# A change to a kernel

A Trainium2 kernel in Tile. Each change is traced through the code before it is run; then its result is given, and at the end why.

## The inputs

From the reference program:

~~~python
D_MODEL = 1024
BATCH = 1
SEQ = 512
DEPTH = 1
N_META = 16
RWKV_HEAD_DIM = 64
RWKV_HEADS = D_MODEL // RWKV_HEAD_DIM
RWKV_WIDTH = RWKV_HEADS * RWKV_HEAD_DIM
DECAY_LORA = 64
AAA_LORA = 64
GATE_LORA = 160
RWKV_LN_EPS = 64e-5
DIFF_HEAD_DIM = 64
DIFF_HEADS = D_MODEL // (2 * DIFF_HEAD_DIM)
DIFF_V_DIM = 2 * DIFF_HEAD_DIM
DIFF_QK_WIDTH = 2 * DIFF_HEADS * DIFF_HEAD_DIM
DIFF_V_WIDTH = DIFF_HEADS * DIFF_V_DIM
ROPE_THETA = 500000.0
ROPE_DIM = DIFF_HEAD_DIM // 4
D_FF = 4 * D_MODEL
N_BRANCH = 2
Q_BLOCK = 128
NORM_EPS = 1e-5
SUBLN_EPS = 1e-5
RWKV_COLS = 3 * RWKV_WIDTH + DECAY_LORA + AAA_LORA + GATE_LORA
DIFF_COLS = 2 * DIFF_QK_WIDTH + DIFF_V_WIDTH
GATE_COLS = N_BRANCH * D_MODEL
N_IN = RWKV_COLS + DIFF_COLS + GATE_COLS
kernel_name = "hybrid_rwkv7_diffattn_gated_block"
_first_inputs = setup_inputs
_narrow_inputs = setup_inputs
~~~

The reference program's inputs, by name, type and shape:

~~~text
x: float32 [1, 512, 1024]
meta_tokens: float32 [16, 1024]
norm_mix_w: float32 [1, 1024]
w_in: float32 [1, 1024, 8480]
rwkv_mu: float32 [1, 3360]
rwkv_w0: float32 [1, 1024]
rwkv_w2: float32 [1, 64, 1024]
rwkv_a0: float32 [1, 1024]
rwkv_a2: float32 [1, 64, 1024]
rwkv_g2: float32 [1, 160, 1024]
rwkv_k_k: float32 [1, 1024]
rwkv_k_a: float32 [1, 1024]
rwkv_r_k: float32 [1, 16, 64]
rwkv_ln_w: float32 [1, 1024]
rwkv_ln_b: float32 [1, 1024]
rwkv_w_o: float32 [1, 1024, 1024]
diff_lq1: float32 [1, 64]
diff_lk1: float32 [1, 64]
diff_lq2: float32 [1, 64]
diff_lk2: float32 [1, 64]
diff_subln_w: float32 [1, 128]
diff_w_o: float32 [1, 1024, 1024]
w_out: float32 [1, 1024, 1024]
norm_mlp_w: float32 [1, 1024]
mlp_w1: float32 [1, 1024, 4096]
mlp_w2: float32 [1, 4096, 1024]
final_norm_w: float32 [1024]
~~~

## The kernel

This version passes the check below. Parts that the changes do not touch are left out, as marked.

~~~python
import math
from contextlib import ExitStack
import numpy as np
import concourse.bass as bass
import concourse.tile as tile
from concourse import mybir
from concourse._compat import with_exitstack
F32 = mybir.dt.float32
F32R = mybir.dt.float32r
BF16 = mybir.dt.bfloat16
AF = mybir.ActivationFunctionType
ALU = mybir.AluOpType
AX = mybir.AxisListType
PSUM = bass.MemoryType.PSUM
DRAM = bass.MemoryType.DRAM
P = 128
D = 1024
NT = D // P
S = 512
M = 16
T = S + M
TH = T // 2
PT = 576
# ... lines 24 to 30 stand in the diff
C_Q = 3360
C_G = 6432
EXPC = math.exp(-0.5)
LAM0 = 0.8 - 0.6 * math.exp(-0.3 * 0)
NORM_EPS = 1e-5
GN_EPS = 64e-5
R_NM, R_MU, R_W0, R_A0, R_KK, R_KA, R_RK, R_LW, R_LB, R_NF, R_SUB = 0, 8, 35, 43, 51, 59, 67, 75, 83, 91, 99
NROW = 100
K_ID, K_STR, K_INC, K_BLK, K_ONE, K_CAU, K_RST, K_COS, K_SIN = 0, 128, 192, 256, 384, 512, 640, 640 + 576, 640 + 576 + 528
KN = K_SIN + 528
def constants():
# ... lines 42 to 52 left out
    ang = (np.arange(T, dtype=np.float32)[None] * inv.astype(np.float32)[:, None]).astype(np.float32)
    sgn = np.where((p % 16) < 8, -1.0, 1.0)[:, None]
    k[:, K_COS:K_COS + T] = np.cos(ang.astype(np.float64))[p % 8]
    k[:, K_SIN:K_SIN + T] = np.sin(ang.astype(np.float64))[p % 8] * sgn
    return k
DBG = {}
@with_exitstack
def hybrid_layer(ctx: ExitStack, tc: tile.TileContext, ins, out):
    nc = tc.nc
    def dbg(name, ap):
        if name in DBG:
            nc.sync.dma_start(out=DBG[name], in_=ap)
# ... lines 65 to 80 stand in the diff
        nc.scalar.activation(out=hi, in_=src, func=AF.Copy)
        (lo_eng or nc.vector).tensor_tensor(out=lo, in0=src, in1=hi.bitcast(F32), op=ALU.subtract)
    def mm(o, l, r, start, stop):
        nc.tensor.matmul(o, lhsT=l, rhs=r, start=start, stop=stop)
    def mm3(outs, l_hi, l_lo, r_hi, r_lo, start, stop):
        for ps, cs in outs:
            mm(ps, l_hi, r_hi[:, cs], start, False)
        for ps, cs in outs:
            mm(ps, l_hi, r_lo[:, cs], False, False)
        for ps, cs in outs:
            mm(ps, l_lo, r_hi[:, cs], False, stop)
    kc = const.tile([P, KN - 2 * T], F32, name="kc")
    nc.sync.dma_start(out=kc, in_=ins["consts"][:, 0:KN - 2 * T])
    ident = kc[:, K_ID:K_ID + P]
    m_str = kc[:, K_STR:K_STR + C]
    m_inc = kc[:, K_INC:K_INC + C]
    blk = kc[:, K_BLK:K_BLK + P]
    ones = kc[:, K_ONE:K_ONE + P]
    rst = kc[:, K_RST:K_RST + PT]
    eps = const.tile([P, 4], F32, name="eps")
    nc.vector.memset(eps[:, 2:3], 0.5)
    nc.vector.memset(eps[:, 3:4], -0.5 * EXPC)
    halfs = const.tile([P, 16], F32, name="halfs")
# ... lines 104 to 106 left out
    par = const.tile([P, NROW], F32, name="par")
    par2 = const.tile([P, NROW], F32, name="par2")
    lam = const.tile([P, 1], F32, name="lam")
    hstack = ExitStack()
    with tc.using_default_side("right"):
        hpool = hstack.enter_context(tc.tile_pool(name="hpool", bufs=1))
    h_hi = [hpool.tile([P, T], F32R, tag=f"hh{k}", name=f"hh{k}") for k in range(NT)]
    h_lo = [hpool.tile([P, T], F32R, tag=f"hl{k}", name=f"hl{k}") for k in range(NT)]
    def rms_scale(pool, src, n, sq):
        st = pool.tile([P, 2], F32, tag="st", name="st", bufs=4)
# ... lines 117 to 120 left out
    with tc.tile_pool(name="p0", bufs=2) as p0, tc.tile_pool(name="ps0", bufs=2, space=PSUM) as ps0:
# ... lines 122 to 165 left out
        nc.vector.tensor_scalar(out=lam, in0=lam, scalar1=LAM0, scalar2=None, op0=ALU.add)
        for t, n in [(t, P) for t in xt] + [(mt, M)]:
            sq = p0.tile([P, D], F32, tag="sq", name="sq")
            rs = rms_scale(p0, t, n, sq)
            nc.vector.tensor_scalar(out=t, in0=t, scalar1=rs, scalar2=None, op0=ALU.mult)
        pm = ps0.tile([P, NT, M], F32, tag="pm", name="pm", bufs=1)
        for j in range(NT):
            nc.tensor.transpose(out=pm[:, j, :], in_=mt[:, P * j:P * (j + 1)], identity=ident[0:M, 0:M])
        for j in range(NT):
            ps = ps0.tile([P, S], F32, tag="tp", name="tp")
            for i in range(4):
                nc.tensor.transpose(out=ps[:, P * i:P * (i + 1)], in_=xt[i][:, P * j:P * (j + 1)], identity=ident)
            w = par[:, R_NM + j:R_NM + j + 1]
# ... lines 179 to 193 stand in the diff
        nc.sync.dma_start(out=rope, in_=ins["consts"][:, K_COS:K_COS + 2 * T].rearrange("p (a t) -> p a t", a=2))
        cau = pa.tile([P, P], BF16, name="cau", bufs=1)
        nc.vector.tensor_copy(cau, kc[:, K_CAU:K_CAU + P])
# ... lines 197 to 206 stand in the diff
            qk = []
            for a in range(2):
                for h in range(2):
# ... lines 210 to 218 stand in the diff
                        proj_a(c0, x)
                    qk.append(x)
            xx = pa.tile([P, T], F32, tag="xx", name="xx", bufs=1)
            yy = pa.tile([P, T], F32, tag="yy", name="yy", bufs=1)
            for i, x in enumerate(qk):
                for s in range(2):
                    o = 32 * i + 16 * s
                    nc.sync.dma_start(out=xx[o:o + 16, :], in_=x[64 * s:64 * s + 16, :])
# ... lines 227 to 230 left out
            nc.vector.tensor_tensor(out=xx, in0=xx, in1=yy, op=ALU.add)
# ... lines 232 to 236 left out
            vs = []
# ... lines 238 to 251 left out
        def softmax(q, k, i, s):
# ... lines 253 to 259 left out
            rs = pa.tile([P, 2], F32, tag="rs", name="rs", bufs=4)
# ... lines 261 to 278 left out
        def attend(hd, q, k, v):
            vh, vl = v
            ops = bank_a("o", 1)
            for half in range(2):
# ... lines 283 to 315 left out
                for j in range(nb):
                    last = j == nb - 1
                    cs = slice(256 * j, 256 * j + (P if last else 256))
# ... lines 319 to 325 left out
            mm(pss, ones, osq, True, True)
            nc.scalar.activation(out=osq, in_=pss, func=AF.Sqrt, bias=eps[:, 0:1], scale=1.0 / P)
            rin = pa.tile([P, S], F32, tag="rin", name="rin", bufs=1)
            nc.vector.reciprocal(rin, osq)
            of = pa.tile([P, S], F32, tag="of", name="of", bufs=2)
            nc.vector.scalar_tensor_tensor(out=of, in0=ops, scalar=par2[:, R_SUB:R_SUB + 1], in1=rin, op0=ALU.mult, op1=ALU.mult)
            nc.sync.dma_start(out=od_d[:, hd, :], in_=of)
        ready = heads(0)
        for hp in range(4):
            now = ready
            for h in range(2):
                attend(2 * hp + h, *now[h])
# ... lines 338 to 343 stand in the diff
    th_d = dram.tile([P, 2 * NT, S], F32, name="th_d")
    with tc.tile_pool(name="pr", bufs=1) as pr_, tc.tile_pool(name="psr", bufs=2, space=PSUM) as psr:
        def bank_r(tag, bufs):
            return psr.tile([P, S], F32, tag=tag, name=tag, bufs=bufs)
        def pj():
            return bank_r("pj", 2)
        def sm():
            return bank_r("sm", 2)
        def py():
            return bank_r("py", 1)
        def gm():
            return bank_r("gm", 2)
# ... lines 356 to 373 stand in the diff
        proj_r(C_W, R_MU + 24, wa[:, OFF:PT])
        nc.scalar.activation(out=wa[0:64, OFF:PT], in_=wa[0:64, OFF:PT], func=AF.Tanh)
        for i in range(2):
            g = gs[:, i, :]
# ... lines 378 to 510 stand in the diff
            nc.vector.transpose(out=T1.rearrange("p u s -> p s u"), in_=Tm.rearrange("p t s -> p s t"))
            Td = pr_.tile([P, 32, 32], F32, tag="s4", name="Td", bufs=3)
            nc.vector.transpose(out=Td.rearrange("p u t -> p t u"), in_=Tm)
            for q in (1, 3, 0, 2):
                r = slice(32 * q, 32 * q + 32)
                o = 32 * (q % 2)
                nc.scalar.activation(out=TT[r, :, o:o + 32], in_=Td[r, 0:n, :], func=AF.Copy)
                if q % 2:
                    nc.gpsimd.memset(TT[r, :, 0:32], 0.0)
            for u0 in range(0, n, 6):
                us = range(u0, u0 + 6)
                pb = pr_.tile([P, 192], F32, tag="pb", name="pb", bufs=2)
                ps = gm()[:, 0:192]
                for h in range(2):
                    r = slice(64 * h, 64 * h + 32)
                    r2 = slice(64 * h + 32, 64 * h + 64)
                    for u in us:
                        mm(ps[r2, 32 * (u - u0):32 * (u - u0) + 32], N2u[r, u, :], T1[r, u, :], True, True)
                nc.scalar.activation(out=pb[32:64], in_=ps[32:64], func=AF.Copy)
                nc.vector.tensor_copy(pb[96:128], ps[96:128])
                ps = gm()[:, 0:192]
                for h in range(2):
                    r = slice(64 * h, 64 * h + 32)
                    r2 = slice(64 * h + 32, 64 * h + 64)
                    for u in us:
                        mm(ps[r, 32 * (u - u0):32 * (u - u0) + 32], pb[r2, 32 * (u - u0):32 * (u - u0) + 32], TT[r2, u, 32:64], True, True)
                pv = ps.rearrange("p (u t) -> p u t", t=32)
# ... lines 538 to 544 stand in the diff
            def values(c):
                t = pr_.tile([P, 2, 2, 2, C], F32, tag="suv", name="suv", bufs=3)
                pv = py()
                for pr in range(2):
# ... lines 549 to 566 stand in the diff
                for pr in range(2):
                    for h in range(2):
# ... lines 569 to 575 stand in the diff
                    pS = sm()
                    for h in range(2):
# ... lines 578 to 584 stand in the diff
                            nc.vector.scalar_tensor_tensor(out=nxt[r, 0, h, pr, :], in0=pS[r, C * pr:C * (pr + 1)], scalar=eC[r, pr, c:c + 1], in1=sd[r, pr, :], op0=ALU.mult, op1=ALU.add)
                if c > 0:
                    t0 = 64 * ((c - 1) % 2)
                    for h in range(2):
                        r = slice(64 * h, 64 * h + 64)
# ... lines 590 to 597 stand in the diff
            yv = Yg.rearrange("p r c h d -> p (r c h) d")
            mean = pr_.tile([P, 16], F32, tag="mean", name="mean")
# ... lines 600 to 609 stand in the diff
            for pr in range(2):
                ct = 2 * grp + pr
                ps = py()
                for i in range(4):
                    nc.tensor.transpose(out=ps[:, P * i:P * (i + 1)], in_=Yg[:, pr, i, :, :], identity=ident)
                yf = pr_.tile([P, S], F32, tag="yf", name="yf")
# ... lines 616 to 622 stand in the diff
                nc.sync.dma_start(out=g2t, in_=ins["rwkv_g2"][0, :, P * ct:P * (ct + 1)].rearrange("(a p) c -> p a c", a=2))
                ps = py()
                for a in range(2):
                    mm(ps, g2t[:, a, :], gs[:, a, :], a == 0, a == 1)
                nc.vector.tensor_tensor(out=yf, in0=ps, in1=yf, op=ALU.mult)
# ... lines 628 to 635 stand in the diff
            chain(G)
            old = G
        finish(3, old)
# ... lines 639 to 648 stand in the diff
    hstack.close()
# ... lines 650 to 656 stand in the diff
        po = ostack.enter_context(tc.tile_pool(name="po", bufs=1))
    od = []
    for k in range(NT):
        f = po.tile([P, S], F32, tag="f", name="f", bufs=1)
        nc.sync.dma_start(out=f, in_=od_d[:, k, :])
# ... lines 662 to 672 stand in the diff
        return pc_.tile([P, S], F32R, tag="x", name=name, bufs=48)
    def bank():
        return psc.tile([P, S], F32, tag="bk", name="bk", bufs=7)
    orr = []
    for k in range(NT):
        f = pc_.tile([P, S], F32, tag="rl", name="rl", bufs=4)
        nc.sync.dma_start(out=f, in_=or_d[:, k, :])
        hi, lo = slot(), slot()
        split_to(f, hi, lo)
# ... lines 682 to 688 stand in the diff
        t1 = pc_.tile([P, S], F32, tag="rl", name="rl", bufs=4)
        nc.sync.dma_start(out=t1, in_=th_d[:, NT + i, :])
        nc.vector.tensor_tensor(out=th, in0=th, in1=t1, op=ALU.add)
        hi, lo = slot(), slot()
        nc.scalar.activation(out=hi, in_=th, func=AF.Copy, scale=0.5)
        nc.vector.scalar_tensor_tensor(out=lo, in0=th, scalar=0.5, in1=hi.bitcast(F32), op0=ALU.mult, op1=ALU.subtract)
        mg.append((hi, lo))
    ostack.close()
    with tc.using_default_side("right"):
        pd = ctx.enter_context(tc.tile_pool(name="pd", bufs=1))
    res = []
    for i in range(4):
        t = pd.tile([P, D], F32, tag=f"res{i}", name=f"res{i}")
        nc.sync.dma_start(out=t, in_=ins["x"][0, P * i:P * (i + 1), :])
        res.append(t)
# ... lines 704 to 719 stand in the diff
        o = res[i][:, 512 * c:512 * (c + 1)]
        nc.vector.tensor_tensor(out=o, in0=ps, in1=o, op=ALU.add)
    moving(ins["w_out"][0], 0, NT, mg, add_res)
    for i in range(4):
        dbg(f"res{i}", res[i])
    hn = []
    for i in range(4):
        t = pd.tile([P, D], F32, tag="hn", name="hn", bufs=4)
        rs = rms_scale(pd, res[i], P, t)
        nc.vector.tensor_scalar(out=t, in0=res[i], scalar1=rs, scalar2=None, op0=ALU.mult)
        hn.append(t)
    h2 = []
    for j in range(NT):
        ps = bank()
        for i in range(4):
            nc.tensor.transpose(out=ps[:, P * i:P * (i + 1)], in_=hn[i][:, P * j:P * (j + 1)], identity=ident)
        w = par[:, R_NF + j:R_NF + j + 1]
        hi, lo = slot(), slot()
        nc.scalar.activation(out=hi, in_=ps, func=AF.Copy, scale=w)
        nc.vector.scalar_tensor_tensor(out=lo, in0=ps, scalar=w, in1=hi.bitcast(F32), op0=ALU.mult, op1=ALU.subtract)
        h2.append((hi, lo))
# ... lines 741 to 747 stand in the diff
            nc.scalar.activation(out=hi, in_=r, func=AF.Square)
            nc.vector.tensor_tensor(out=r, in0=r, in1=r, op=ALU.mult)
            nc.vector.tensor_tensor(out=lo, in0=r, in1=hi.bitcast(F32), op=ALU.subtract)
            hid.append((hi, lo))
        moving(ins["mlp_w2"][0], 16 * half, 16, hid, add_res)
    fw = pd.tile([P, D], F32, name="fw")
    nc.sync.dma_start(out=fw, in_=ins["final_norm_w"].partition_broadcast(P))
    for i in range(4):
        t = pd.tile([P, D], F32, tag="hn", name="hn", bufs=4)
        rs = rms_scale(pd, res[i], P, t)
        nc.vector.scalar_tensor_tensor(out=t, in0=res[i], scalar=rs, in1=fw, op0=ALU.mult, op1=ALU.mult)
        nc.sync.dma_start(out=out[0, P * i:P * (i + 1), :], in_=t)
_INS = ["x", "meta_tokens", "norm_mix_w", "w_in", "rwkv_mu", "rwkv_w0", "rwkv_w2", "rwkv_a0", "rwkv_a2", "rwkv_g2",
# ... lines 761 to 778 left out
~~~

## The check

Each version is built for the chip and then run in the instruction-level simulator with its race detector on. The run must end, and the outputs must be finite and agree with the reference within bounds. A version can fail by a data race, a semaphore race, a deadlock, NaN or inf, wrong values, a read of memory that it has not written, or a refusal by the build. The simulator fills memory that was never written with NaN and refuses most reads of bytes that still belong to an earlier tile. Tile gives a tile its slot at its first write; tiles of one tag take their slots in the order in which the code first writes them, while other ready work may be reordered; a deadlock over slots is found when the kernel is built. The race detector takes semaphore waits and drains, with what follows from them, as order. Queue order serves between TensorE's matmuls and transposes, except in the row-tile case below; on another engine it does not order a compute instruction's write after an earlier compute instruction's read, whatever the distance. It also counts as data races, when nothing orders them, two engines on one PSUM bank and 32-partition quadrant, reads included; two matmuls from different row tiles of one tiling mode into one bank and quadrant; and two Pool instructions in which different Q7 cores both read or both write the same 16 partitions, the cores being counted from each operand's start partition. A wait on an engine's compute instruction covers its earlier compute instructions. Most reads of SBUF or PSUM bytes last written under another tensor's name are refused, padding included.

## Change 1, to the kernel above

~~~diff
--- before.py
+++ after.py
@@ -24,7 +24,6 @@
 PH = PT // 2
 OFF = PT - T
 NC = 9
-NRAW = 3
 C = 64
 DFF = 4 * D
 C_W = 3072
@@ -65,16 +64,24 @@
     const = ctx.enter_context(tc.tile_pool(name="const", bufs=1))
     wpool = ctx.enter_context(tc.tile_pool(name="wpool", bufs=2))
     dram = ctx.enter_context(tc.tile_pool(name="dram", bufs=1, space=DRAM))
-    state = {"n": 0}
-    def load_raw(w, k0, nk, c0, ncol, pool=None, bufs=NRAW):
-        t = (pool or wpool).tile([P, nk * ncol], F32, tag="raw", name="raw", bufs=bufs)
+    wtiles = {}
+    def load_raw(w, k0, nk, c0, ncol, pool, tag, bufs):
+        t = pool.tile([P, nk * ncol], F32, tag=tag, name=tag, bufs=bufs)
         v = t.rearrange("p (k c) -> p k c", k=nk)
         nc.sync.dma_start(out=v, in_=w[k0 * P:(k0 + nk) * P, c0:c0 + ncol].rearrange("(k p) c -> p k c", p=P))
         return v
-    def split(src, pool=None, tag="w", lo_eng=None, bufs=2):
-        shape = list(src.shape)
-        hi = (pool or wpool).tile(shape, F32R, tag=tag + "hi", name=tag + "hi", bufs=bufs)
-        lo = (pool or wpool).tile(shape, F32R, tag=tag + "lo", name=tag + "lo", bufs=bufs)
+    def weights(w, k0, nk, c0, ncol, how=None, lo_eng=None):
+        pool, tag, per, nraw, nsp = how or wtiles["how"]
+        out = []
+        for k in range(0, nk, per):
+            hi, lo = split(load_raw(w, k0 + k, per, c0, ncol, pool, tag + "raw", nraw), pool, tag, lo_eng, nsp)
+            out += [(hi[:, i, :], lo[:, i, :]) for i in range(per)]
+        return out
+    def split(src, pool, tag, lo_eng=None, bufs=2):
+        n = math.prod(src.shape[1:])
+        hi, lo = (pool.tile([P, n], F32R, tag=tag + x, name=tag + x, bufs=bufs) for x in ("hi", "lo"))
+        if len(src.shape) == 3:
+            hi, lo = (x.rearrange("p (a b) -> p a b", b=src.shape[-1]) for x in (hi, lo))
         split_to(src, hi, lo, lo_eng)
         return hi, lo
     def split_to(src, hi, lo, lo_eng=None):
@@ -179,15 +186,13 @@
             for dst, src in ((slice(M, T), ps), (slice(0, M), pm[:, j, :])):
                 nc.scalar.activation(out=h_hi[j][:, dst], in_=src, func=AF.Copy, scale=w)
                 nc.vector.scalar_tensor_tensor(out=h_lo[j][:, dst], in0=src, scalar=w, in1=h_hi[j][:, dst].bitcast(F32), op0=ALU.mult, op1=ALU.subtract)
+    SMALL = (wpool, "w", 4, 3, 2)
     HALVES = (slice(0, TH), slice(TH, T))
-    def proj(ps, whi, wlo, c0, real, m=P):
-        outs = [(ps, slice(M, T))] if real else [(ps[:, i, 0:TH], HALVES[i]) for i in range(2)]
-        for k in range(NT):
-            mm3(outs, whi[:, k, c0:c0 + m], wlo[:, k, c0:c0 + m], h_hi[k], h_lo[k], k == 0, k == NT - 1)
     w_in = ins["w_in"][0]
     od_d = dram.tile([P, NT, S], F32, name="od_d")
     or_d = dram.tile([P, NT, S], F32, name="or_d")
-    with tc.tile_pool(name="pa", bufs=2) as pa, tc.tile_pool(name="psa", bufs=2, space=PSUM) as psa:
+    with tc.tile_pool(name="pa", bufs=2) as pa, tc.tile_pool(name="wa", bufs=1) as wa_pool, tc.tile_pool(name="psa", bufs=2, space=PSUM) as psa:
+        wtiles["how"] = (wa_pool, "w", 8, 3, 2)
         def bank_a(tag, bufs, shape=(P, S)):
             return psa.tile(list(shape), F32, tag=tag, name=tag, bufs=bufs)
         rope = pa.tile([P, 2, T], F32, name="rope", bufs=1)
@@ -197,10 +202,10 @@
         idb = pa.tile([P, P], BF16, name="idb", bufs=1)
         nc.vector.tensor_copy(idb, ident)
         def proj_a(c0, dst):
-            whi, wlo = split(load_raw(w_in, 0, NT, c0, P))
+            ws = weights(w_in, 0, NT, c0, P)
             outs = [(bank_a("pj", 3, (P, TH)), h) for h in HALVES]
             for k in range(NT):
-                mm3(outs, whi[:, k, :], wlo[:, k, :], h_hi[k], h_lo[k], k == 0, k == NT - 1)
+                mm3(outs, *ws[k], h_hi[k], h_lo[k], k == 0, k == NT - 1)
             for ps, cs in outs:
                 nc.scalar.activation(out=dst[:, cs], in_=ps, func=AF.Copy)
         def heads(hp):
@@ -210,9 +215,10 @@
                     c0 = C_Q + a * D + P * (2 * hp + h)
                     x = pa.tile([P, T], F32, tag="qk", name="qk", bufs=6)
                     if a == 0:
-                        whi, wlo = split(load_raw(w_in, 0, NT, c0, P))
+                        ws = weights(w_in, 0, NT, c0, P)
                         ps = bank_a("pj", 3)
-                        proj(ps, whi, wlo, 0, True)
+                        for k in range(NT):
+                            mm3([(ps, slice(M, T))], *ws[k], h_hi[k], h_lo[k], k == 0, k == NT - 1)
                         nc.gpsimd.memset(x[:, 0:M], 0.0)
                         nc.scalar.activation(out=x[:, M:T], in_=ps, func=AF.Copy, scale=0.125)
                     else:
@@ -338,6 +344,7 @@
             if hp < 3:
                 ready = heads(hp + 1)
     dbg("od", od_d)
+    wtiles["how"] = SMALL
     psf = ctx.enter_context(tc.tile_pool(name="psf", bufs=1, space=PSUM))
     with tc.using_default_side("right"):
         gpool = hstack.enter_context(tc.tile_pool(name="gpool", bufs=1))
@@ -356,18 +363,17 @@
         def cv(t):
             return t.rearrange("p (c t) -> p c t", t=C)
         def proj_r(c0, mc, dst, m=P):
-            whi, wlo = split(load_raw(w_in, 0, NT, c0, P))
-            pc = pr_.tile([P, T + 1], F32, tag="pc", name="pc", bufs=2)
-            pm = pr_.tile([P, T], F32, tag="pm", name="pm", bufs=2)
-            nc.gpsimd.memset(pc[:m, 0:1], 0.0)
+            ws = weights(w_in, 0, NT, c0, P)
+            sh = pr_.tile([P, T + 1], F32, tag="sh", name="sh", bufs=2)
+            nc.gpsimd.memset(sh[:m, 0:1], 0.0)
+            o = T - dst.shape[-1]
             for cs in HALVES:
                 ps = pj()[:, 0:TH]
                 for k in range(NT):
-                    mm3([(ps, cs)], whi[:, k, :], wlo[:, k, :], h_hi[k], h_lo[k], k == 0, k == NT - 1)
-                nc.scalar.activation(out=pc[:m, cs.start + 1:cs.stop + 1], in_=ps[:m], func=AF.Copy)
-                nc.scalar.activation(out=pm[:m, cs], in_=ps[:m], func=AF.Copy, scale=par2[:m, mc:mc + 1])
-            o = T - dst.shape[-1]
-            nc.vector.scalar_tensor_tensor(out=dst, in0=pc[:m, o:T], scalar=par[:m, mc:mc + 1], in1=pm[:m, o:T], op0=ALU.mult, op1=ALU.add)
+                    mm3([(ps, cs)], *ws[k], h_hi[k], h_lo[k], k == 0, k == NT - 1)
+                nc.scalar.activation(out=sh[:m, cs.start + 1:cs.stop + 1], in_=ps[:m], func=AF.Copy, scale=par[:m, mc:mc + 1])
+                a = max(cs.start, o)
+                nc.vector.scalar_tensor_tensor(out=dst[:, a - o:cs.stop - o], in0=ps[:m, a - cs.start:TH], scalar=par2[:m, mc:mc + 1], in1=sh[:m, a:cs.stop], op0=ALU.mult, op1=ALU.add)
         wa = pr_.tile([P, PT], F32, name="wa")
         gs = pr_.tile([80, 2, S], F32, name="gs")
         nc.vector.memset(wa[:, 0:OFF], 0.0)
@@ -378,133 +384,133 @@
             proj_r(C_W + P + 80 * i, R_MU + 25 + i, g, 80)
             nc.scalar.activation(out=g, in_=g, func=AF.Tanh, scale=0.5)
             nc.vector.tensor_scalar(out=g, in0=g, scalar1=0.5, scalar2=0.5, op0=ALU.mult, op1=ALU.add)
-        def prepare(grp):
-            G = {"k": [], "v": [], "r": [], "kk": [], "a": [], "e": []}
-            for pr in range(2):
-                ct = 2 * grp + pr
-                ks = pr_.tile([P, PT], F32, tag="ks", name="ks", bufs=2)
-                vs = pr_.tile([P, PT], F32, tag="vs", name="vs", bufs=3)
-                rs = pr_.tile([P, S], F32, tag="rsh", name="rsh", bufs=3)
-                nc.gpsimd.memset(ks[:, 0:OFF], 0.0)
-                nc.gpsimd.memset(vs[:, 0:OFF], 0.0)
-                for dst, a in ((ks[:, OFF:PT], 1), (rs, 0), (vs[:, OFF:PT], 2)):
-                    proj_r(a * D + P * ct, R_MU + 8 * a + ct, dst)
-                G["k"].append(ks)
-                G["v"].append(vs)
-                G["r"].append(rs)
-            E = G["E"] = pr_.tile([P, 2, NC, C + 1], F32, tag="E", name="E")
-            nc.gpsimd.memset(E[:, :, :, 0:1], 1.0)
-            for pr in range(2):
-                ct = 2 * grp + pr
-                ctc = slice(P * ct, P * (ct + 1))
-                def col(r, t=par):
-                    return t[:, r + ct:r + ct + 1]
-                ks = G["k"][pr]
-                kk = pr_.tile([P, PT], F32, tag="kk", name="kk", bufs=2)
-                nc.scalar.activation(out=kk, in_=ks, func=AF.Copy, scale=col(R_KK))
-                sq = pr_.tile([P, 640], F32, tag="tt", name="sq", bufs=2)[:, 0:PT]
-                nc.scalar.activation(out=sq, in_=kk, func=AF.Square)
-                ps = pj()
-                for b in range(5):
-                    t0 = min(P * b, PT - P)
-                    mm(ps[:, 2 * b:2 * b + 2], sq[:, t0:t0 + P], blk[:, 0:P:C], True, True)
-                nrm = pr_.tile([P, 5, 2], F32, tag="nrm", name="nrm", bufs=2)
-                nc.vector.tensor_scalar(out=nrm, in0=ps[:, 0:10].rearrange("p (a b) -> p a b", b=2), scalar1=1e-24, scalar2=None, op0=ALU.max)
-                nc.gpsimd.tensor_tensor(out=nrm, in0=nrm, in1=halfs[:, 0:10].rearrange("p (a b) -> p a b", b=2), op=ALU.pow)
-                nrb = pr_.tile([P, 640], F32, tag="tt", name="nrb", bufs=2).rearrange("p (a b c) -> p a b c", a=5, b=2)
-                nc.scalar.activation(out=nrb, in_=nrm.unsqueeze(3).to_broadcast((P, 5, 2, C)), func=AF.Copy)
-                pk = pj()
-                for b in range(4):
-                    mm(pk[:, P * b:P * (b + 1)], nrb[:, b, :, :], ident, True, True)
-                nc.vector.tensor_tensor(out=kk[:, 0:S], in0=pk, in1=kk[:, 0:S], op=ALU.mult)
-                pk = pj()
-                mm(pk[:, 0:C], nrb[64:128, 4, :, :], ident[64:128, 64:128], True, True)
-                nc.vector.tensor_tensor(out=kk[:, S:PT], in0=pk[:, 0:C], in1=kk[:, S:PT], op=ALU.mult)
-                w2t = pr_.tile([P, P], F32, tag="w2t", name="w2t", bufs=2)
-                nc.sync.dma_start(out=w2t[0:64, :], in_=ins["rwkv_w2"][0, :, ctc])
-                nc.sync.dma_start(out=w2t[64:128, :], in_=ins["rwkv_a2"][0, :, ctc])
-                def low_rank(r, dst, bias):
-                    for i in range(2):
-                        ps = pj()[:, 0:PH]
-                        mm(ps, w2t[r, :], wa[r, PH * i:PH * (i + 1)], True, True)
-                        nc.scalar.activation(out=dst[:, PH * i:PH * (i + 1)], in_=ps, func=AF.Tanh, scale=0.5, bias=bias)
-                av = pr_.tile([P, PT], F32, tag="av", name="av", bufs=2)
-                low_rank(slice(64, 128), av, col(R_A0, par2))
-                t = pr_.tile([P, 640], F32, tag="tt", name="t", bufs=2)[:, 0:PT]
-                nc.scalar.activation(out=t, in_=av, func=AF.Identity, scale=col(R_KA, par2), bias=col(R_KK, par2))
-                nc.vector.tensor_tensor(out=ks, in0=t, in1=ks, op=ALU.mult)
-                nc.scalar.activation(out=av, in_=av, func=AF.Identity, scale=0.5, bias=eps[:, 2:3])
-                nc.vector.tensor_tensor(out=av, in0=av, in1=kk, op=ALU.mult)
-                ld = pr_.tile([P, PT], F32, tag="ld", name="ld", bufs=2)
-                low_rank(slice(0, 64), ld, col(R_W0, par2))
-                nc.scalar.activation(out=ld, in_=ld, func=AF.Identity, scale=-0.5 * EXPC, bias=eps[:, 3:4])
-                L = pr_.tile([P, 640], F32, tag="tt", name="L", bufs=2)[:, 0:PT]
-                nc.vector.tensor_tensor_scan(L, rst, ld, 0.0, ALU.mult, ALU.add)
-                nc.scalar.activation(out=E[:, pr, :, 1:C + 1], in_=cv(L), func=AF.Exp)
-                nc.scalar.activation(out=ld, in_=L, func=AF.Exp, scale=-1.0)
-                G["kk"].append(kk)
-                G["a"].append(av)
-                G["e"].append(ld)
+        def group():
+            G = {"v": [], "r": []}
+            for name, shape, n in (("AR", (5, 2, 3, C), 3), ("GR", (4, 2, 2, C), 3), ("KB", (2, 2, 4, C), 3)):
+                G[name] = [pr_.tile([P] + list(shape), F32, tag=name, name=name, bufs=n) for _ in range(2)]
+            G["ND"] = pr_.tile([P, 16, 2, 32], F32, tag="s4", name="ND", bufs=3)
+            G["N21"] = pr_.tile([P, NC, 2, 32], F32, tag="N21", name="N21")
+            G["eC"] = pr_.tile([P, 2, NC], F32, tag="eC", name="eC", bufs=2)
+            nc.gpsimd.memset(G["ND"][:, NC:16, :, :], 0.0)
             return G
+        def prepare(grp, pr, G):
+            ct = 2 * grp + pr
+            ctc = slice(P * ct, P * (ct + 1))
+            def col(r, t=par):
+                return t[:, r + ct:r + ct + 1]
+            def temp(name):
+                return pr_.tile([P, 640], F32, tag="tt", name=name, bufs=3)
+            ks = pr_.tile([P, PT], F32, tag="ks", name="ks")
+            vs = pr_.tile([P, PT], F32, tag="vs", name="vs", bufs=4)
+            rs = pr_.tile([P, S], F32, tag="rsh", name="rsh", bufs=4)
+            nc.gpsimd.memset(ks[:, 0:OFF], 0.0)
+            nc.gpsimd.memset(vs[:, 0:OFF], 0.0)
+            for dst, a in ((ks[:, OFF:PT], 1), (rs, 0), (vs[:, OFF:PT], 2)):
+                proj_r(a * D + P * ct, R_MU + 8 * a + ct, dst)
+            G["v"].append(vs)
+            G["r"].append(rs)
+            kk = pr_.tile([P, PT], F32, tag="kk", name="kk", bufs=2)
+            nc.scalar.activation(out=kk, in_=ks, func=AF.Copy, scale=col(R_KK))
+            sq = temp("sq")[:, 0:PT]
+            nc.scalar.activation(out=sq, in_=kk, func=AF.Square)
+            ps = pj()
+            for b in range(5):
+                t0 = min(P * b, PT - P)
+                mm(ps[:, 2 * b:2 * b + 2], sq[:, t0:t0 + P], blk[:, 0:P:C], True, True)
+            nrm = pr_.tile([P, 5, 2], F32, tag="nrm", name="nrm", bufs=2)
+            nc.vector.tensor_scalar(out=nrm, in0=ps[:, 0:10].rearrange("p (a b) -> p a b", b=2), scalar1=1e-24, scalar2=None, op0=ALU.max)
+            nc.gpsimd.tensor_tensor(out=nrm, in0=nrm, in1=halfs[:, 0:10].rearrange("p (a b) -> p a b", b=2), op=ALU.pow)
+            nrb = temp("nrb").rearrange("p (a b c) -> p a b c", a=5, b=2)
+            nc.scalar.activation(out=nrb, in_=nrm.unsqueeze(3).to_broadcast((P, 5, 2, C)), func=AF.Copy, scale=-1.0)
+            pk = pj()
+            for b in range(4):
+                mm(pk[:, P * b:P * (b + 1)], nrb[:, b, :, :], ident, True, True)
+            nc.vector.tensor_tensor(out=kk[:, 0:S], in0=pk, in1=kk[:, 0:S], op=ALU.mult)
+            pk = pj()
+            mm(pk[:, 0:C], nrb[64:128, 4, :, :], ident[64:128, 64:128], True, True)
+            nc.vector.tensor_tensor(out=kk[:, S:PT], in0=pk[:, 0:C], in1=kk[:, S:PT], op=ALU.mult)
+            w2t = pr_.tile([P, P], F32, tag="w2t", name="w2t", bufs=2)
+            nc.sync.dma_start(out=w2t[0:64, :], in_=ins["rwkv_w2"][0, :, ctc])
+            nc.sync.dma_start(out=w2t[64:128, :], in_=ins["rwkv_a2"][0, :, ctc])
+            def low_rank(r, dst, bias):
+                for i in range(2):
+                    ps = pj()[:, 0:PH]
+                    mm(ps, w2t[r, :], wa[r, PH * i:PH * (i + 1)], True, True)
+                    nc.scalar.activation(out=dst[:, PH * i:PH * (i + 1)], in_=ps, func=AF.Tanh, scale=0.5, bias=bias)
+            BK = pr_.tile([P, NC, 2, C], F32, tag="BK", name="BK", bufs=2)
+            av = temp("av")[:, 0:PT]
+            low_rank(slice(64, 128), av, col(R_A0, par2))
+            t = temp("t")[:, 0:PT]
+            nc.scalar.activation(out=t, in_=av, func=AF.Identity, scale=col(R_KA, par2), bias=col(R_KK, par2))
+            nc.vector.tensor_tensor(out=BK[:, :, 1, :], in0=cv(t), in1=cv(ks), op=ALU.mult)
+            nc.scalar.activation(out=av, in_=av, func=AF.Identity, scale=-0.5, bias=halfs[:, 0:1])
+            nc.vector.tensor_tensor(out=BK[:, :, 0, :], in0=cv(av), in1=cv(kk), op=ALU.mult)
+            ld = pr_.tile([P, PT], F32, tag="ld", name="ld", bufs=2)
+            low_rank(slice(0, 64), ld, col(R_W0, par2))
+            nc.scalar.activation(out=ld, in_=ld, func=AF.Identity, scale=-0.5 * EXPC, bias=eps[:, 3:4])
+            L = temp("L")[:, 0:PT]
+            nc.vector.tensor_tensor_scan(L, rst, ld, 0.0, ALU.mult, ALU.add)
+            E = pr_.tile([P, NC, C + 1], F32, tag="E", name="E", bufs=2)
+            nc.gpsimd.memset(E[:, :, 0:1], 1.0)
+            nc.scalar.activation(out=E[:, :, 1:C + 1], in_=cv(L), func=AF.Exp)
+            nc.scalar.activation(out=ld, in_=L, func=AF.Exp, scale=-1.0)
+            nc.gpsimd.tensor_copy(G["eC"][:, pr, :], E[:, :, C])
+            return BK, kk, ld, E
         def masked(out, ps, m, n):
             nc.vector.tensor_tensor(out=out, in0=ps, in1=m.unsqueeze(1).to_broadcast((out.shape[0], n, m.shape[-1])), op=ALU.mult)
-        def products(grp, G):
-            for name, shape in (("AR", (NC, 2, 3, C)), ("GR", (NC - 1, 2, 2, C)), ("KB", (2, 2, NC - 1, C)), ("ND", (16, 2, 32)),
-                                ("N21", (NC, 2, 32)), ("eC", (2, NC))):
-                G[name] = pr_.tile([P] + list(shape), F32, tag=name, name=name)
-            E, AR, GR, KB, ND, N21 = (G[x] for x in ("E", "AR", "GR", "KB", "ND", "N21"))
-            nc.gpsimd.memset(ND[:, NC:16, :, :], 0.0)
-            nc.gpsimd.tensor_copy(G["eC"], E[:, :, :, C])
-            for pr in range(2):
-                ct = 2 * grp + pr
-                kk, av, ks, ei, rs = (cv(G[x][pr]) for x in ("kk", "a", "k", "e", "r"))
-                for r, b in ((slice(0, 64), 0), (slice(64, 128), 2)):
-                    nc.vector.scalar_tensor_tensor(out=AR[r, :, pr, b, :], in0=kk[r], scalar=-1.0, in1=E[r, pr, :, 0:C], op0=ALU.mult, op1=ALU.mult)
-                nc.vector.tensor_tensor(out=AR[:, 1:NC, pr, 1, :], in0=rs, in1=E[:, pr, 1:NC, 1:C + 1], op=ALU.mult)
-                BK = pr_.tile([P, NC, 2, C], F32, tag="s4", name="BK", bufs=3)
-                for r, b in ((slice(0, 64), 0), (slice(64, 128), 1)):
-                    nc.vector.tensor_tensor(out=BK[r, :, b, :], in0=av[r], in1=ei[r], op=ALU.mult)
-                    nc.vector.tensor_tensor(out=BK[r, :, 1 - b, :], in0=ks[r], in1=ei[r], op=ALU.mult)
-                for h in range(2):
-                    r = slice(64 * h, 64 * h + 64)
-                    rk = slice(64 - 64 * h, 128 - 64 * h)
-                    ra, rb = slice(64 * h, 64 * h + 32), slice(64 * h + 32, 64 * h + 64)
-                    for c0 in (1, 5):
-                        cs = slice(c0, c0 + 4)
-                        ps = gm().rearrange("p (c b t) -> p c b t", c=4, b=2)
-                        for c in range(4):
-                            mm(ps[:, c, :, :], BK[r, c0 + c, :, :], AR[r, c0 + c, pr, h:h + 2, :], True, True)
-                        masked(ND[ra, cs, pr, :], ps[ra, :, h, 0:32], m_str[ra, 0:32], 4)
-                        masked(ND[rb, cs, pr, :], ps[rb, :, h, 32:64], m_str[rb, 32:64], 4)
-                        nc.scalar.activation(out=N21[ra, cs, pr, :], in_=ps[ra, :, h, 32:64], func=AF.Copy)
-                        masked(AR[rk, cs, pr, 2 * h, :], ps[rk, :, h, :], m_str[rk], 4)
-                        masked(GR[:, c0 - 1:c0 + 3, pr, h, :], ps[:, :, 1 - h, :], m_inc, 4)
+        def products(grp, pr, i, G, BK, kk, ld, E):
+            ct = 2 * grp + pr
+            ND, N21 = G["ND"], G["N21"]
+            kkv, ei, rs = cv(kk), cv(ld), cv(G["r"][pr])
+            AR, GR, KB = G["AR"][i], G["GR"][i], G["KB"][i]
+            a, b = ((0, 5), (5, 9))[i]
+            c0, o = 4 * i + 1, 1 - i
+            cs = slice(c0, c0 + 4)
+            rv = rs[:, 4 * i:4 * i + 4]
+            for r, q in ((slice(0, 64), 0), (slice(64, 128), 2)):
+                nc.vector.tensor_tensor(out=AR[r, 0:b - a, pr, q, :], in0=kkv[r, a:b], in1=E[r, a:b, 0:C], op=ALU.mult)
+            nc.vector.tensor_tensor(out=AR[:, o:o + 4, pr, 1, :], in0=rv, in1=E[:, cs, 1:C + 1], op=ALU.mult)
+            nc.vector.scalar_tensor_tensor(out=rv, in0=rv, scalar=par[:, R_RK + ct:R_RK + ct + 1], in1=BK[:, cs, 1, :], op0=ALU.mult, op1=ALU.mult)
+            nc.vector.tensor_tensor(out=BK[:, a:b], in0=BK[:, a:b], in1=ei[:, a:b].unsqueeze(2).to_broadcast((P, b - a, 2, C)), op=ALU.mult)
+            b0, b1 = slice(0, 32), slice(32, 64)
+            for h in range(2):
+                r = slice(64 * h, 64 * h + 64)
+                rk = slice(64 - 64 * h, 128 - 64 * h)
+                ra, rb = slice(64 * h, 64 * h + 32), slice(64 * h + 32, 64 * h + 64)
+                ps = gm().rearrange("p (c b t) -> p c b t", c=4, b=2)
+                for c in range(4):
+                    mm(ps[:, c, :, :], BK[r, c0 + c, :, :], AR[r, o + c, pr, h:h + 2, :], True, True)
+                masked(ND[ra, cs, pr, :], ps[b0, :, h, 0:32], m_str[b0, 0:32], 4)
+                masked(ND[rb, cs, pr, :], ps[b1, :, h, 32:64], m_str[b1, 32:64], 4)
+                nc.scalar.activation(out=N21[ra, cs, pr, :], in_=ps[b0, :, h, 32:64], func=AF.Copy)
+                masked(AR[rk, o:o + 4, pr, 2 * h, :], ps[64:128, :, h, :], m_str[64:128], 4)
+                masked(GR[:, :, pr, h, :], ps[:, :, 1 - h, :], m_inc, 4)
+                if i == 0:
                     p0 = gm()[:, 0:C]
                     mm(p0, BK[r, 0, :, :], AR[r, 0, pr, 2 * h, :], True, True)
-                    nc.vector.tensor_tensor(out=ND[ra, 0, pr, :], in0=p0[ra, 0:32], in1=m_str[ra, 0:32], op=ALU.mult)
-                    nc.vector.tensor_tensor(out=ND[rb, 0, pr, :], in0=p0[rb, 32:64], in1=m_str[rb, 32:64], op=ALU.mult)
-                    nc.scalar.activation(out=N21[ra, 0, pr, :], in_=p0[ra, 32:64], func=AF.Copy)
-                    nc.vector.tensor_tensor(out=AR[rk, 0, pr, 2 * h, :], in0=p0[rk], in1=m_str[rk], op=ALU.mult)
-                for h in range(2):
-                    r = slice(64 * h, 64 * h + 64)
-                    ps = gm()
-                    for c in range(NC - 1):
-                        nc.tensor.transpose(out=ps[:, C * c:C * (c + 1)], in_=BK[r, c, :, :], identity=ident[r, r])
-                    nc.scalar.activation(out=KB[:, h, pr, :, :], in_=cv(ps), func=AF.Copy)
-                rs, ks = G["r"][pr], G["k"][pr]
-                nc.vector.scalar_tensor_tensor(out=rs, in0=rs, scalar=par[:, R_RK + ct:R_RK + ct + 1], in1=ks[:, C:PT], op0=ALU.mult, op1=ALU.mult)
+                    nc.vector.tensor_tensor(out=ND[ra, 0, pr, :], in0=p0[b0, 0:32], in1=m_str[b0, 0:32], op=ALU.mult)
+                    nc.vector.tensor_tensor(out=ND[rb, 0, pr, :], in0=p0[b1, 32:64], in1=m_str[b1, 32:64], op=ALU.mult)
+                    nc.scalar.activation(out=N21[ra, 0, pr, :], in_=p0[b0, 32:64], func=AF.Copy)
+                    nc.vector.tensor_tensor(out=AR[rk, 0, pr, 2 * h, :], in0=p0[64:128], in1=m_str[64:128], op=ALU.mult)
+            ps = gm().rearrange("p (h c t) -> p h c t", h=2, c=4)
+            for h in range(2):
+                r = slice(64 * h, 64 * h + 64)
+                for c in range(4):
+                    nc.tensor.transpose(out=ps[:, h, c, :], in_=BK[r, 4 * i + c, :, :], identity=ident[r, r])
+            nc.scalar.activation(out=KB[:, :, pr, :, :], in_=ps, func=AF.Copy)
         def inverse(G):
             n = 2 * NC
             TT = G["TT"] = pr_.tile([P, n, C], F32, tag="TT", name="TT")
             NDu = G["ND"].rearrange("p c r t -> p (c r) t")
             N2u = G["N21"].rearrange("p c r t -> p (c r) t")
-            Dm, Tm, tmp = (pr_.tile([P, 32, 32], F32, tag="s4", name=x, bufs=3) for x in ("Dm", "Tm", "tmp"))
+            Dm, Tm = (pr_.tile([P, 32, 32], F32, tag="s4", name=x, bufs=3) for x in ("Dm", "Tm"))
+            tmp = pr_.tile([P, 256], F32, tag="tmp", name="tmp")
             nc.gpsimd.memset(Tm, 0.0)
             nc.gpsimd.memset(Tm.rearrange("p a b -> p (a b)")[:, 0:1024:33], 1.0)
             nc.vector.transpose(out=Dm, in_=NDu.rearrange("p u t -> p t u"))
             for j in range(31):
                 m, w = 31 - j, j + 1
-                tv = tmp[:, 0:m, 0:w]
+                tv = tmp[:, 0:m * w].rearrange("p (a b) -> p a b", a=m)
                 nc.vector.tensor_tensor(out=tv, in0=Dm[:, j + 1:32, j:j + 1].to_broadcast((P, m, w)), in1=Tm[:, j:j + 1, 0:w].to_broadcast((P, m, w)), op=ALU.mult)
                 nc.vector.tensor_tensor(out=Tm[:, j + 1:32, 0:w], in0=Tm[:, j + 1:32, 0:w], in1=tv, op=ALU.add)
             T1 = pr_.tile([P, 32, 32], F32, tag="s4", name="T1", bufs=3)
@@ -538,7 +544,7 @@
                 nc.scalar.activation(out=TT[0:32, u0:u0 + 6, 32:64], in_=pv[0:32], func=AF.Copy)
                 nc.vector.tensor_copy(TT[64:96, u0:u0 + 6, 32:64], pv[64:96])
         def chain(G):
-            AR, GR, KB, TT, eC = (G[x] for x in ("AR", "GR", "KB", "TT", "eC"))
+            TT, eC = G["TT"], G["eC"]
             Yg = G["Yg"] = pr_.tile([P, 2, 4, 2, C], F32, tag="Yg", name="Yg")
             def rd(ps):
                 return ps[:, 0:2 * C].rearrange("p (r d) -> p r d", r=2)
@@ -549,18 +555,19 @@
                     nc.tensor.transpose(out=pv[0:64, P * pr:P * (pr + 1)], in_=G["v"][pr][:, C * c:C * (c + 1)], identity=ident)
                 pvv = pv[0:64, 0:256].rearrange("p (r h d) -> p h r d", r=2, h=2)
                 for h in range(2):
-                    for i in range(2):
-                        nc.scalar.activation(out=t[64 - 64 * h:128 - 64 * h, i, h], in_=pvv[:, h], func=AF.Copy)
+                    nc.scalar.activation(out=t[64 - 64 * h:128 - 64 * h, 0, h], in_=pvv[:, h], func=AF.Copy)
+                nc.scalar.activation(out=t[64:128, 1], in_=pvv, func=AF.Copy)
                 return t
             nxt = values(0)
             nc.gpsimd.memset(nxt[0:64, 0, 0], 0.0)
             nc.gpsimd.memset(nxt[64:128, 0, 1], 0.0)
             for c in range(NC):
                 suv = nxt
+                AR, ca = G["AR"][c >= 5], c - 5 * (c >= 5)
                 px = sm()
                 for pr in range(2):
                     for h in range(2):
-                        mm(px[64 * h:64 * h + 64, C * pr:C * (pr + 1)], AR[:, c, pr, 2 * h, :], suv[:, 0, h, pr, :], True, True)
+                        mm(px[64 * h:64 * h + 64, C * pr:C * (pr + 1)], AR[:, ca, pr, 2 * h, :], suv[:, 0, h, pr, :], True, True)
                 x1 = pr_.tile([P, 2, C], F32, tag="x1", name="x1", bufs=2)
                 nc.scalar.activation(out=x1, in_=rd(px), func=AF.Copy)
                 pu = sm()
@@ -569,7 +576,7 @@
                         r = slice(64 * h, 64 * h + 64)
                         mm(pu[r, C * pr:C * (pr + 1)], TT[r, 2 * c + pr, :], x1[r, pr, :], True, True)
                 nc.scalar.activation(out=suv[0:64, 1, 0], in_=rd(pu)[0:64], func=AF.Copy)
-                nc.vector.tensor_copy(suv[64:128, 1, 1], rd(pu)[64:128])
+                nc.vector.tensor_copy(suv[0:64, 1, 1], rd(pu)[64:128])
                 if c < NC - 1:
                     nxt = values(c + 1)
                     sd = pr_.tile([P, 2, C], F32, tag="sd", name="sd", bufs=2)
@@ -578,7 +585,7 @@
                         r = slice(64 * h, 64 * h + 64)
                         nc.gpsimd.tensor_tensor(out=sd[r], in0=suv[r, 0, h], in1=eC[r, :, c].unsqueeze(2).to_broadcast((64, 2, C)), op=ALU.mult)
                         for pr in range(2):
-                            mm(pS[r, C * pr:C * (pr + 1)], KB[:, h, pr, c, :], suv[:, 1, h, pr, :], True, True)
+                            mm(pS[r, C * pr:C * (pr + 1)], G["KB"][c // 4][:, h, pr, c % 4, :], suv[:, 1, h, pr, :], True, True)
                     for h in range(2):
                         r = slice(64 * h, 64 * h + 64)
                         for pr in range(2):
@@ -590,8 +597,8 @@
                         ps = py()
                         for pr in range(2):
                             o = ps[t0:t0 + 64, C * pr:C * (pr + 1)]
-                            mm(o, AR[r, c, pr, 1, :], suv[r, 0, h, pr, :], True, False)
-                            mm(o, GR[:, c - 1, pr, h, :], suv[:, 1, h, pr, :], False, True)
+                            mm(o, AR[r, ca, pr, 1, :], suv[r, 0, h, pr, :], True, False)
+                            mm(o, G["GR"][(c - 1) // 4][:, (c - 1) % 4, pr, h, :], suv[:, 1, h, pr, :], False, True)
                         nc.scalar.activation(out=Yg[t0:t0 + 64, :, (c - 1) // 2, h, :], in_=rd(ps)[t0:t0 + 64], func=AF.Copy)
         def finish(grp, G):
             Yg = G["Yg"]
@@ -600,10 +607,11 @@
             nc.vector.tensor_reduce(out=mean, in_=yv, axis=AX.X, op=ALU.add)
             nc.vector.tensor_scalar(out=mean, in0=mean, scalar1=-1.0 / C, scalar2=None, op0=ALU.mult)
             nc.vector.tensor_tensor(out=yv, in0=yv, in1=mean.unsqueeze(2).to_broadcast((P, 16, C)), op=ALU.add)
-            ysq = pr_.tile([P, 16, C], F32, tag="ysq", name="ysq")
-            nc.scalar.activation(out=ysq, in_=yv, func=AF.Square)
             var = pr_.tile([P, 16], F32, tag="var", name="var")
-            nc.vector.tensor_reduce(out=var, in_=ysq, axis=AX.X, op=ALU.add)
+            for i in range(2):
+                ysq = pr_.tile([P, 8, C], F32, tag="yf", name="ysq")
+                nc.scalar.activation(out=ysq, in_=yv[:, 8 * i:8 * i + 8, :], func=AF.Square)
+                nc.vector.tensor_reduce(out=var[:, 8 * i:8 * i + 8], in_=ysq, axis=AX.X, op=ALU.add)
             nc.vector.tensor_scalar(out=var, in0=var, scalar1=1.0 / C, scalar2=GN_EPS, op0=ALU.mult, op1=ALU.add)
             nc.gpsimd.tensor_tensor(out=var, in0=var, in1=halfs, op=ALU.pow)
             nc.vector.tensor_tensor(out=yv, in0=yv, in1=var.unsqueeze(2).to_broadcast((P, 16, C)), op=ALU.mult)
@@ -616,7 +624,7 @@
                 nc.scalar.activation(out=yf, in_=ps, func=AF.Identity, scale=par[:, R_LW + ct:R_LW + ct + 1], bias=par[:, R_LB + ct:R_LB + ct + 1])
                 ps = py()
                 mm(ps, blk, G["r"][pr], True, True)
-                bv = pr_.tile([P, S], F32, tag="bv", name="bv")
+                bv = G["r"][pr]
                 nc.vector.tensor_tensor(out=bv, in0=ps, in1=G["v"][pr][:, C:PT], op=ALU.mult)
                 nc.vector.tensor_tensor(out=yf, in0=yf, in1=bv, op=ALU.add)
                 g2t = pr_.tile([80, 2, P], F32, tag="g2t", name="g2t")
@@ -628,8 +636,11 @@
                 nc.sync.dma_start(out=or_d[:, ct, :], in_=yf)
         old = None
         for grp in range(4):
-            G = prepare(grp)
-            products(grp, G)
+            G = group()
+            made = [prepare(grp, pr, G) for pr in range(2)]
+            for i in range(2):
+                for pr in range(2):
+                    products(grp, pr, i, G, *made[pr])
             inverse(G)
             if old:
                 finish(grp - 1, old)
@@ -639,10 +650,8 @@
         dbg("or", or_d)
         for m in range(2 * NT):
             ps = psf.tile([P, S], F32, tag="fil", name="fil")
-            for k in range(0, NT, 4):
-                whi, wlo = split(load_raw(w_in, k, 4, C_G + P * m, P, gpool, 1), gpool, "g", bufs=1)
-                for kk in range(4):
-                    mm3([(ps, slice(M, T))], whi[:, kk, :], wlo[:, kk, :], h_hi[k + kk], h_lo[k + kk], k + kk == 0, k + kk == NT - 1)
+            for k, w in enumerate(weights(w_in, 0, NT, C_G + P * m, P, (gpool, "g", 2, 3, 2))):
+                mm3([(ps, slice(M, T))], *w, h_hi[k], h_lo[k], k == 0, k == NT - 1)
             th = gpool.tile([P, S], F32, tag="th", name="th", bufs=1)
             nc.scalar.activation(out=th, in_=ps, func=AF.Tanh, scale=0.5)
             nc.sync.dma_start(out=th_d[:, m, :], in_=th)
@@ -650,7 +659,7 @@
     full = slice(0, S)
     def stat(ps, w, act):
         for k in range(NT):
-            mm3([(ps, full)], w[0][:, k, :], w[1][:, k, :], act[k][0], act[k][1], k == 0, k == NT - 1)
+            mm3([(ps, full)], *w[k], act[k][0], act[k][1], k == 0, k == NT - 1)
         return ps
     ostack = ExitStack()
     with tc.using_default_side("right"):
@@ -662,11 +671,13 @@
         od.append(split(f, po, "od", bufs=NT))
     for m in range(NT):
         ps = psf.tile([P, S], F32, tag="fil", name="fil")
-        stat(ps, split(load_raw(ins["diff_w_o"][0], 0, NT, P * m, P)), od)
+        stat(ps, weights(ins["diff_w_o"][0], 0, NT, P * m, P), od)
         th = po.tile([P, S], F32, tag="th", name="th", bufs=2)
         nc.sync.dma_start(out=th, in_=th_d[:, NT + m, :])
         nc.vector.scalar_tensor_tensor(out=th, in0=th, scalar=1.0, in1=ps, op0=ALU.add, op1=ALU.mult)
         nc.sync.dma_start(out=th_d[:, NT + m, :], in_=th)
+    wc = ctx.enter_context(tc.tile_pool(name="wc", bufs=1))
+    wtiles["how"] = (wc, "w", 8, 3, 2)
     pc_ = ctx.enter_context(tc.tile_pool(name="pc", bufs=1))
     psc = ctx.enter_context(tc.tile_pool(name="psc", bufs=1, space=PSUM))
     def slot(name="x"):
@@ -682,7 +693,7 @@
         orr.append((hi, lo))
     mg = []
     for i in range(NT):
-        ps = stat(bank(), split(load_raw(ins["rwkv_w_o"][0], 0, NT, P * i, P)), orr)
+        ps = stat(bank(), weights(ins["rwkv_w_o"][0], 0, NT, P * i, P), orr)
         th = pc_.tile([P, S], F32, tag="rl", name="rl", bufs=4)
         nc.sync.dma_start(out=th, in_=th_d[:, i, :])
         nc.vector.scalar_tensor_tensor(out=th, in0=th, scalar=1.0, in1=ps, op0=ALU.add, op1=ALU.mult)
@@ -704,16 +715,14 @@
     def moving(w, k0, nk, lhs, evac):
         for c in range(2):
             acc = [bank() for _ in range(4)]
-            for k in range(0, nk, 2):
-                whi, wlo = split(load_raw(w, k0 + k, 2, 512 * c, 512))
-                for kk in range(2):
-                    hi, lo = lhs[k + kk]
-                    st, sp = k + kk == 0, k + kk == nk - 1
-                    for i in range(4):
-                        ts = slice(P * i, P * (i + 1))
-                        mm(acc[i], hi[:, ts], whi[:, kk, :], st, False)
-                        mm(acc[i], hi[:, ts], wlo[:, kk, :], False, False)
-                        mm(acc[i], lo[:, ts], whi[:, kk, :], False, sp)
+            for k, (whi, wlo) in enumerate(weights(w, k0, nk, 512 * c, 512, (wc, "w", 2, 3, 2))):
+                hi, lo = lhs[k]
+                st, sp = k == 0, k == nk - 1
+                for i in range(4):
+                    ts = slice(P * i, P * (i + 1))
+                    mm(acc[i], hi[:, ts], whi, st, False)
+                    mm(acc[i], hi[:, ts], wlo, False, False)
+                    mm(acc[i], lo[:, ts], whi, False, sp)
             for i in range(4):
                 evac(i, c, acc[i])
     def add_res(i, c, ps):
@@ -741,7 +750,7 @@
     for half in range(2):
         hid = []
         for m in range(16):
-            ps = stat(bank(), split(load_raw(ins["mlp_w1"][0], 0, NT, 2048 * half + P * m, P)), h2)
+            ps = stat(bank(), weights(ins["mlp_w1"][0], 0, NT, 2048 * half + P * m, P), h2)
             r = pc_.tile([P, S], F32, tag="rl", name="rl", bufs=4)
             nc.scalar.activation(out=r, in_=ps, func=AF.Relu)
             hi, lo = slot(), slot()
~~~

### Trace

1. Hunks in order.
- `load_raw`/`split`/`weights`: `NRAW` goes; pool, tag, k-tiles per load (`per`) and bufs come from `how`; hi/lo become flat `[P, n]` tiles.
- `proj` removed; `SMALL = (wpool, "w", 4, 3, 2)`; attention uses pool `wa` with `per` 8.
- `proj_r`: `pc`, `pm` replaced by `sh`; VectorE now reads PSUM `ps`.
- `group`/`prepare`: `AR`, `GR`, `KB` become pairs with bufs 3; `ND` joins tag `s4`; `BK` gets its own tag; the minus sign moves into `nrb`.
- `products`: per half `i`; `BK` order is fixed (b, k); both heads' transposes go into one `gm()` tile.
- `inverse`: `tmp` is `[P, 256]`.
- `values`/`chain`: new `suv` layout and half indices.
- `finish`: `ysq` in tag `yf`; `bv` aliases `G["r"][pr]`.
- Gate loop, the callers of `stat`, `moving`, MLP: all call `weights`; pool `wc` is added.

2. Do the weight slots deadlock? `SMALL` gives two hi/lo pairs per call with `nsp` 2. In `proj_r` both pairs serve both `HALVES`, so two slots are exactly enough, and the next call's splits wait for this call's matmuls of the second half, which need nothing later. `moving` with `nk` 16 and `per` 2 makes eight pairs on two slots. Pair 2 waits for the matmuls of k = 0, 1, which need only pair 0, `lhs` and four of seven `bk` slots. The gate loop has the same shape with four pairs. No cycle appears in the dependencies.

3. `proj_r` indices. T = 528, TH = 264. For `rs`, `o` = 16. Half 0: `a` = 16, `dst[:, 0:248]`, `ps[:, 16:264]`, `sh[:, 16:264]`, written by `sh[:, 1:265]`. Half 1: `a` = 264, `dst[:, 248:512]`, `ps[:, 0:264]`, `sh[:, 264:528]`; column 264 comes from half 0 and 265 to 528 from half 1. With `o` = 0, column 0 comes from the memset. ScalarE and VectorE both read `ps`, but the VectorE instruction reads `sh`, which that ScalarE instruction writes, so it follows it. One tensor input is in PSUM, which is legal.

4. Signs. `nrb` is scaled by −1, so `kk` holds −k̂, and `AR = kk·E` equals the old `−1·kk·E`. `av` becomes −0.5·tanh + `halfs[:, 0:1]`. `halfs` is the exponent in `pow` for `nrm` and `var`, both multiplied in afterwards, which points to −0.5; its fill is in lines left out. Then `av` = −sigmoid and `BK[:, :, 0]` = sigmoid·k̂, as before. `rv` is overwritten with `BK[:, cs, 1, :]` before the `ei` scaling of `BK[:, a:b]`: i = 0 reads chunks 1 to 4 and then scales 0 to 4; i = 1 reads 5 to 8, still unscaled. The values hold.

5. Slots of `tt` and `s4`. `tt`, bufs 3: `sq`, `nrb`, `av`, `t` (takes the slot of `sq`, dead after the norm matmuls), `L` (slot of `nrb`). `ks` has one slot and is last read inside `prepare`. `BK`, `kk`, `ld`, `E` have two slots for two `pr`. `s4`, bufs 3, first writes: `ND`, `Tm`, `Dm`, then `T1` waits for `ND` (last read by the transpose into `Dm`), and `Td` waits for `Dm` (last read in the loop). The next `ND` takes the slot of `Tm`. `tmp`: the largest `m * w` is 16·16 = 256, which fits exactly.

6. Slots of `AR`, `GR`, `KB`, bufs 3. Group 0 takes two. Group 1 half 0 takes the third; half 1 waits for group 0 half 0, released by `chain` at c = 4 (`AR`, `GR`) or c = 3 (`KB`). `chain` of group 0 needs `TT`, `eC` (bufs 2), `v` (bufs 4), none produced by group 1. `ysq` and `yf` share one slot in write order `ysq`, `ysq`, `yf`, `yf`, each 2 KiB and dead before the next. These waits all end.

7. Layout in `chain`. `BK` columns are b then k, so `ps` partitions 0:64 hold b rows and 64:128 k rows for both heads. `suv[0:64, 1, h]` receives U and `t[64:128, 1]` receives V from `pvv`, matching `GR` and `KB`. `AR` at c = 0 is `G["AR"][0]`, `ca` 0; c = 4 gives `ca` 4; c = 5 gives half 1, `ca` 0, written with `o` = 0; c = 8 gives `ca` 3. `KB[c // 4]` at c = 7 is chunk `4 * 1 + 3`. All indices are written before use. `masked` into `ND[rb]` reads `m_str[b1]` with the PSUM input on the same partitions; only the output shifts by a multiple of 32.

8. The transposes into `KB`. Old code took `ps = gm()` inside `for h`, one tile per head. New code:
`ps = gm().rearrange("p (h c t) -> p h c t", h=2, c=4)` once, then
`nc.tensor.transpose(out=ps[:, h, c, :], in_=BK[r, 4 * i + c, :, :], identity=ident[r, r])`.
`gm()` is `[P, 512]` fp32, 2048 bytes, one bank. For h = 0 the operands sit on partitions 0:64 and write columns 0 to 255; for h = 1 they sit on 64:128 and write columns 256 to 511. The input is 64 × 128, so every output spans 128 partitions, all four quadrants. The Trainium skill, "TensorE: Matmul & The Clock Gate", states that a transpose is a matmul and that the row position follows the operands' start partition: these are row tiles 0 and 64 of one 64-row mode.

9. Does anything order h = 0 before h = 1? The transpose (h = 1, c = 0) directly follows (h = 0, c = 3) on TensorE. Its columns are disjoint, it reads `BK` and `ident` only, and the evacuation `KB[:, :, pr, :, :]` comes after all eight. No read by another engine lies between, so only queue order remains. The Trainium skill, "PSUM — Partial Sum Buffer", states that different row tiles cannot use one bank at once, that software must synchronise them, and that disjoint columns do not help. The check excludes queue order across row tiles. The conflict arises at grp 0, pr 0, i 0.

10. Other row-tile writes. The products matmuls take a fresh `gm()` per `h`, and `p0` likewise. In `chain`, `px` and `pS` use all 128 rows; `pu` writes rows `r` into output partitions `r`, different quadrants. `low_rank` takes a new `pj()` each time. Step 8 is the only new shared bank.

11. Space. `wpool` shrinks to 3·2048 + 4·2048 = 14336 bytes from 28672; `wa` and `wc` add 28672 in their phases. `AR` grows from 13824 to 23040, `GR` and `KB` from 8192 to 12288 each, `BK` adds 9216, while `ND`, `ysq`, `bv`, `pm` and one `ks` go. The totals for the phases of `p0` and `pa` cannot be formed, since some of their tiles are in lines left out.

12. Weighing. Slots, indices and values close. A refusal for space remains possible but is not shown by the printed lines. The bank shared by two row tiles in step 9 holds on every schedule and is met in the first `products` call. The forecast is a data race on that `gm` bank.

Verdict before the run: it fails with a data race (chance of passing: 12 in 100).

### Result

The version failed with a data race.

~~~text
PsumBankConflict: PSUM bank conflict (core 0): PE WRITE(gm_4114) and the earlier PE WRITE(gm_4114) both use PSUM bank 3, partitions 0-31, and nothing orders them: the earlier instruction is PE instruction #2247 and engine PE is only synchronized with PE instructions through #2224. PSUM collision: two Tensor Engine matmuls from different row tiles (stationary operands at SBUF partitions 0 and 64, tiling mode 64x128) write the same PSUM bank quadrant (partitions 0-127 and 0-127) without ordering. The PE array runs different row tiles of one tiling mode concurrently; on trn2 this is NRT error 1004 (PSUM_COLLISION) at 4 or more fp32 columns per matmul and silently wrong sums at 1-2 columns.
Prior Instruction I-4118 :  PE Matmult out=[dt.float32@gm_4114_set+192:[[512, 128], [1, 64]]] in=[dt.float32@kc_63_set:[[1216, 64], [1, 64]], dt.float32@BK_3785_set+384:[[1152, 64], [1, 128]]] start_tensor_calc=True stop_tensor_calc=True is_transpose=True tile_size=(64, 128) tile_position=(0, 0) 
Current Instruction I-4119 :  PE Matmult out=[dt.float32@gm_4114_set+256:[[512, 128], [1, 64]]] in=[dt.float32@kc_63_set+77888:[[1216, 64], [1, 64]], dt.float32@BK_3785_set+73728:[[1152, 64], [1, 128]]] start_tensor_calc=True stop_tensor_calc=True is_transpose=True tile_size=(64, 128) tile_position=(64, 0) 
~~~

## Trying a fix

Steps 8 and 9 found this: I-4118, at column 192 of gm_4114, is h = 0, c = 3, and I-4119, at column 256, is h = 1, c = 0. Each head's transposes need their own gm() bank and copy; no other printed bank shares this slip.

~~~diff
--- before.py
+++ after.py
@@ -493,10 +493,10 @@
                     nc.scalar.activation(out=N21[ra, 0, pr, :], in_=p0[b0, 32:64], func=AF.Copy)
                     nc.vector.tensor_tensor(out=AR[rk, 0, pr, 2 * h, :], in0=p0[64:128], in1=m_str[64:128], op=ALU.mult)
-            ps = gm().rearrange("p (h c t) -> p h c t", h=2, c=4)
             for h in range(2):
                 r = slice(64 * h, 64 * h + 64)
+                ps = gm()[:, 0:4 * C]
                 for c in range(4):
-                    nc.tensor.transpose(out=ps[:, h, c, :], in_=BK[r, 4 * i + c, :, :], identity=ident[r, r])
-            nc.scalar.activation(out=KB[:, :, pr, :, :], in_=ps, func=AF.Copy)
+                    nc.tensor.transpose(out=ps[:, C * c:C * (c + 1)], in_=BK[r, 4 * i + c, :, :], identity=ident[r, r])
+                nc.scalar.activation(out=KB[:, h, pr, :, :], in_=cv(ps), func=AF.Copy)
         def inverse(G):
             n = 2 * NC
~~~

The four transposes of one head stay in one row tile and one bank. The other head takes the second gm slot, and any reuse of a slot waits for its ScalarE copy. The copies fill KB[:, h, pr, :, :] with the same chunks, and no slot is added. The remaining risk is a later fault in chain or finish that the race hid, since the run stopped in the first products call; the printed indices and slots there close. Chance of passing: 82 in 100.

The patched version passed the check.

The run confirms that separate `gm()` banks per head remove the conflict and that it hid no further fault that the check finds; the patched version was not run on a chip. It cures the fault and gives up only the merged evacuation, two ScalarE copies replacing one. A bank for each head is one way; a wait between the two heads' transposes would also have ordered them.

## Why change 1 failed

Different row tiles of one tiling mode may not write one bank and quadrant unordered, and queue order does not order them; the message and the Trainium skill, "PSUM — Partial Sum Buffer", agree. Before the change, `ps = gm()` inside `for h` protected these lines. A chip would likely be harmed too (not run): each transpose writes 64 fp32 columns, above the four at which the skill page measured error 1004.

The trace in hindsight. Step 9 decided it, on the layout of step 8; steps 8, 9 and 10 hold. Step 4 inferred `halfs` = −0.5 from its use in `pow`, its fill being in lines left out, and step 11 left space open. The failing version was built, which settles its space, and the patched version differs only in the `KB` transposes and their evacuation. Its pass bears out the signs, slots and indices of steps 2 to 7 together in the simulator, though no run tested one of them alone. That the conflict arises at grp 0, pr 0, as step 9 says, is likely; the `BK` offset 384 = 3 · 128 in the message fixes only i = 0.

To carry over. When a change merges several PSUM tiles into one to save an evacuation, check the start partitions of the operands of every matmul or transpose that writes it. Different row tiles of one tiling mode that write the same bank and quadrant need separate PSUM tiles or a wait or an explicit drain between them, even with disjoint columns.
